# A change to a kernel

A Trainium2 kernel in raw Bass. Each change is traced through the code before it is run; then its result is given, and at the end why.

## The inputs

From the reference program:

~~~python
D_MODEL = 1024
BATCH = 1
SEQ = 2048
DEPTH = 2
DEC_BATCH = 8
DEC_SEQ = 8
PAST_LEN = 8192
PAGE_SIZE = 128
ATTN_HEADS = 8
KV_HEADS = 2
HEAD_DIM = 64
Q_PER_KV = ATTN_HEADS // KV_HEADS
ATTN_WIDTH = ATTN_HEADS * HEAD_DIM
KV_WIDTH = KV_HEADS * HEAD_DIM
WINDOW = 128
ROPE_THETA = 10000.0
HG_HEADS = 4
HG_DK = 128
HG_DV = 128
HG_KW = HG_HEADS * HG_DK
HG_VW = HG_HEADS * HG_DV
HG_CHUNK = 64
MIX_WIDTH = ATTN_WIDTH + HG_VW
IN_COLS = 2 * ATTN_WIDTH + 2 * KV_WIDTH + 2 * HG_KW + 2 * HG_VW
PLE_DIM = 256
DN_ALPHA = (2 * DEPTH) ** 0.25
DN_BETA = (8 * DEPTH) ** -0.25
NORM_EPS = 1e-5
NEG_INF = -1e30
kernel_name = 'hymba_swa_sink_hgrn2_deepnorm_decode_step'
_drawn_inputs = setup_inputs
def setup_inputs(seed: int = 0) -> dict:
    key = jax.random.key(seed)
    ks = jax.random.split(key, 20)
    cache_w = min(WINDOW, PAST_LEN)
    f32 = jnp.float32
    col_scale = jnp.concatenate([
        jnp.ones((ATTN_WIDTH + KV_WIDTH,), f32),
        jnp.full((KV_WIDTH,), DN_BETA, f32),
        jnp.ones((ATTN_WIDTH + 2 * HG_KW,), f32),
        jnp.full((HG_VW,), DN_BETA, f32),
        jnp.ones((HG_VW,), f32)])
    w_in = jax.random.normal(ks[7], (DEPTH, D_MODEL, IN_COLS), f32) * D_MODEL ** -0.5 * col_scale
    return {
        'x_prompt': jax.random.normal(ks[0], (BATCH, SEQ, D_MODEL), f32),
        'x_sample': jax.random.normal(ks[1], (DEC_BATCH, DEC_SEQ, D_MODEL), f32),
        'cache_k_win': jax.random.normal(ks[2], (DEPTH, DEC_BATCH, cache_w, KV_HEADS, HEAD_DIM), f32),
        'cache_v_win': jax.random.normal(ks[3], (DEPTH, DEC_BATCH, cache_w, KV_HEADS, HEAD_DIM), f32),
        'state_hgrn': 0.3 * jax.random.normal(ks[4], (DEPTH, DEC_BATCH, HG_HEADS, HG_DK, HG_DV), f32),
        'p_prompt': jax.random.normal(ks[5], (DEPTH, BATCH, SEQ, PLE_DIM), f32),
        'p_sample': jax.random.normal(ks[6], (DEPTH, DEC_BATCH, DEC_SEQ, PLE_DIM), f32),
        'w_in': w_in,
        'attn_sinks': 0.5 * jax.random.normal(ks[8], (DEPTH, ATTN_HEADS), f32),
        'attn_norm_g': 1.0 + 0.02 * jax.random.normal(ks[9], (DEPTH, ATTN_WIDTH), f32),
        'hg_lb_logits': 0.5 * jax.random.normal(ks[10], (DEPTH, HG_KW), f32),
        'hg_norm_g': 1.0 + 0.02 * jax.random.normal(ks[11], (DEPTH, HG_VW), f32),
        'w_out': jax.random.normal(ks[12], (DEPTH, MIX_WIDTH, D_MODEL), f32) * MIX_WIDTH ** -0.5 * DN_BETA,
        'ln_g': 1.0 + 0.02 * jax.random.normal(ks[13], (DEPTH, D_MODEL), f32),
        'ln_b': 0.02 * jax.random.normal(ks[14], (DEPTH, D_MODEL), f32),
        'w_ple_proj': jax.random.normal(ks[15], (DEPTH, PLE_DIM, D_MODEL), f32) * PLE_DIM ** -0.5,
        'w_ple_gate': jax.random.normal(ks[16], (DEPTH, D_MODEL, D_MODEL), f32) * D_MODEL ** -0.5,
    }
def setup_inputs(seed=0):
    import zlib
    import numpy as np
    out = dict(_drawn_inputs(seed))
    spreads = {}
    factors = {'attn_sinks': 8.0, 'attn_norm_g': 8.0, 'hg_norm_g': 8.0}
    for name, (base, spread) in spreads.items():
        noise = np.random.default_rng([zlib.crc32(name.encode()), seed]).standard_normal(out[name].shape)
        drawn = base * np.exp(spread * noise) if base else spread * noise
        out[name] = __import__('jax').numpy.asarray(drawn.astype(out[name].dtype))
    for name, factor in factors.items():
        out[name] = (out[name] * factor).astype(out[name].dtype)
    return out
~~~

## The kernel

This version passes the check below. Parts that the changes do not touch are left out, as marked.

~~~python
from contextlib import ExitStack
import numpy as np
import concourse.bass as bass
from concourse import mybir
F32 = mybir.dt.float32
F32R = mybir.dt.float32r
BF16 = mybir.dt.bfloat16
I32 = mybir.dt.int32
ALU = mybir.AluOpType
ACT = mybir.ActivationFunctionType
AX = mybir.AxisListType
P = 128
DEPTH = 2
D = 1024
KC = D // P
SEQ = 2048
DEC_BATCH, DEC_SEQ = 8, 8
DEC = DEC_BATCH * DEC_SEQ
NT = SEQ // P + 1
# ... lines 20 to 37 left out
LEVELS = (64, 32, 16, 8, 4, 2, 1)
NEAR = 32
NEAR_LEVELS = (16, 8, 4, 2, 1)
# ... lines 41 to 47 stand in the diff
    level_mm level_prod level_sub level_took ln_in logf_done lsig_done m_high m_in m_split max_done
    late_done mix_ps mix_st0 mix_st1 ms_done nmax_done normed o_done pT_act pT_dve pT_ps p_high p_in
    p_split ple_ps pnT_sb pv_done qT_sb qf_ps qkT_ps qkT_sb rden_done regrouped rope_mul rope_sum row_in
# ... lines 51 to 57 left out
    def __init__(self, sem, begun=0):
        self.sem, self.begun = sem, begun
    def at(self, value):
        return self.sem, value + self.begun
def following_phase(S, counts):
    return {n: Signal(signal.sem, signal.begun + counts.get(n, 0)) for n, signal in S.items()}
def wait(eng, signal, value):
    if not isinstance(value, int) or value > 0:
        eng.wait_ge(*signal.at(value))
def wait_apart(eng, passed, signal, value):
    eng.wait_ge(*signal.at(value))
    eng.sem_inc(passed.sem, 1)
# ... lines 70 to 81 left out
def counted(value, names):
    return {n: value for n in names.split()}
# ... lines 84 to 93 left out
RECURRENCE_COUNTS = {
    **counted(NT, "x_split x_high z_q z_f z_g z_v zqf_sb qf_ps act_abs act_exp act_ln qT_sb lsig_done kx_done bounds_done gap_done"),
# ... lines 96 to 102 stand in the diff
    **counted(NT, "m_high m_split mix_ps p_high p_split h_sum stats_done var_done ve_done rstd_done centred scaled h_done hT_ps"),
    **counted(NT, "h_high h_low gate_ps tanh_done ple_ps blend y_done"),
    **counted(16 * NT, "m_in row_in p_in"), "ln_in": 32, "y_st0": 16 * (PAIRS + 1), "y_st1": 16 * PAIRS,
    **counted(2 * KC + PC, "w_high w_split"), **counted(NT, "yT_ps yT_sb"), "yT_st": 16 * NT}
class Weights:
    def __init__(self, nc, name, chunks, cols, arrived, counts, rows, gain=lambda c: None, beside=(), apart=0):
        shape = [P, chunks, cols]
        self.chunks, self.arrived, self.counts, self.rows, self.gain = chunks, arrived, counts, rows, gain
        self.apart = apart
        if apart:
            self.sections = []
            with ExitStack() as space:
                for k, size in enumerate((apart, chunks - apart)):
                    shape = [P, size, cols]
                    with nc.sbuf_tensor(f"{name}_whole{k}", shape, F32) as whole:
# ... lines 118 to 121 left out
        with nc.sbuf_tensor(name + "_whole", shape, F32) as self.whole:
            pass
        with ExitStack() as space:
            self.low = space.enter_context(nc.sbuf_tensor(name + "_low", shape, F32R))
            self.high = space.enter_context(nc.sbuf_tensor(name + "_high", shape, F32R))
# ... lines 127 to 132 left out
    def parts(self, first, last):
        (_, low, high), start = (self.sections[0], 0) if last <= self.apart else (self.sections[1], self.apart)
        return high[:, first - start:last - start, :], low[:, first - start:last - start, :]
    def load(self, sp, dram, layer, first, last):
        for c in range(first, last):
            sp.dma_start(self.of(c)[0], self.rows(dram, layer, c)).then_inc(self.arrived[c], 16)
    def round(self, act, S, layer, c):
        act.wait_ge(self.arrived[c], self.counts(c, layer))
        whole, _, high = self.of(c)
        act.activation(high, whole, ACT.Copy,
                       scale=1.0 if self.gain(c) is None else self.gain(c)).then_inc(S["w_high"].sem, 1)
    def remainder(self, eng, S, c):
        whole, low, high = self.of(c)
        high = high.bitcast(F32)
# ... lines 147 to 165 left out
        self.raw = raw
        self.layer, self.dram, self.S, self.weights = layer, dram, S, weights
        self.xh, self.xl = ([weights.beside[f"{n}{k}"] for k in range(2)] for n in ("xh", "xl"))
        self.columns = {"q": slice(0, GW), "f": slice(GW, 2 * GW), "v": slice(2 * GW, 3 * GW), "g": slice(3 * GW, 4 * GW)}
        self.banks = {"q": self.Z[:, 0:512], "f": self.Z[:, 512:1024], "g": self.Z[:, 1024:1536], "v": self.Z[:, 1536:2048]}
        self.done = {"q": S["z_q"], "f": S["z_f"], "v": S["z_v"], "g": S["z_g"]}
    def load_x(self, sp, n):
        S = self.S
        sp.dma_start(self.raw[n][:, :, :], self.dram["xT0" if self.layer == 0 else "xT1"][token_tile(n)])\
            .then_inc((S["x_in0"], S["x_in1"])[n].sem, 16)
    def split_high(self, act, n):
        S = self.S
        act.wait_ge(*(S["x_in0"], S["x_in1"])[n].at(16))
        if n == 0:
            for q in range(4):
                part = act.activation(quarter(self.xh[0][:, :, :], q), strided(self.raw[0][:, :, :], q), ACT.Copy)
        else:
            part = act.activation(self.xh[n][:, :, :], self.raw[n][:, :, :], ACT.Copy)
        part.then_inc(S["x_high"].sem, 1)
    def split_low(self, eng, n):
        S = self.S
# ... lines 187 to 193 left out
        part.then_inc(S["x_split"].sem, 1)
    def project_high(self, pe, whats, c):
        S, w = self.S, self.weights
# ... lines 197 to 199 left out
        for what in whats:
# ... lines 201 to 203 left out
    def project_low(self, pe, whats, c):
        S, w = self.S, self.weights
        w.ready(pe, S, c)
        for what in whats:
            mm = pe.matmul(self.banks[what], self.xh[0][:, c, :], w.low[:, c, self.columns[what]], start=False, stop=(c == KC - 1))
            if c == KC - 1:
                mm.then_inc(self.done[what].sem, 1)
class OutputLead:
    def __init__(self, nc, layer, dram, S, weights, second):
        with nc.psum_tensor(f"o{layer}_MX", [P, D], F32) as self.MX, nc.psum_tensor(f"o{layer}_HT", [P, D], F32) as self.HT:
            pass
        with ExitStack() as space:
            def sb(name, shape, dt=F32):
                return space.enter_context(nc.sbuf_tensor(f"o{layer}_" + name, shape, dt))
            self.mraw = sb("mraw", [P, KC, P])
            mh, ml = (sb(f"{n}0", [P, KC, P], F32R) for n in ("mh", "ml"))
# ... lines 220 to 222 left out
            sb("between", [P, 24])
            self.xrow, self.ln_g, self.ln_b = sb("xrow", [P, D]), sb("ln_g", [P, D]), sb("ln_b", [P, D])
            self.mh, self.ml = ([a, sb(f"{n}1", [P, KC, P], F32R)] for n, a in (("mh", mh), ("ml", ml)))
# ... lines 226 to 229 left out
        self.layer, self.dram, self.S, self.weights = layer, dram, S, weights
        raw1, high1, low1 = second
        self.raw, self.high, self.low = (self.mraw, raw1), (mh, high1), (ml, low1)
    def load_m(self, sp, n):
        sp.dma_start(self.raw[n][:, :, :], self.dram["mixT"][n]).then_inc(self.S["m_in"].sem, 16)
# ... lines 235 to 238 left out
    def load_norm(self, sp):
        for to, name in ((self.ln_g, "ln_g"), (self.ln_b, "ln_b")):
# ... lines 241 to 250 stand in the diff
        act.activation(self.ph[:, :, :], self.praw[:, :, :], ACT.Copy).then_inc(self.S["p_high"].sem, 1)
# ... lines 252 to 255 left out
    def mix(self, pe, n, c):
        S, w = self.S, self.weights
        pe.wait_ge(*S["m_high"].at(n + 1))
        pe.wait_ge(*S["m_split"].at(n + 1))
        w.ready(pe, S, c)
        high, low = w.parts(0, KC)
# ... lines 262 to 265 left out
            mm.then_inc(S["mix_ps"].sem, 1)
class AttentionLead:
    def __init__(self, layer, dram, S, weights):
        self.layer, self.dram, self.S, self.weights = layer, dram, S, weights
        self.xh, self.xl = weights.beside["xh0"], weights.beside["xl0"]
    def load(self, sp, first, last):
        self.weights.load(sp, self.dram, self.layer, first, last)
    def round(self, act, first, last):
        for c in range(first, last):
            self.weights.round(act, self.S, self.layer, c)
    def remainder(self, dve, first, last):
        for c in range(first, last):
            self.weights.remainder(dve, self.S, c)
    def split_high(self, act, turned):
        act.activation(self.xh[:, :, :].rearrange("p c t -> p (c t)"), turned[:, :], ACT.Copy).then_inc(self.S["x_high"].sem, 1)
    def split_low(self, dve, turned):
        dve.wait_ge(*self.S["x_high"].at(1))
        dve.tensor_tensor(self.xl[:, :, :].rearrange("p c t -> p (c t)"), turned[:, :],
                          self.xh[:, :, :].bitcast(F32).rearrange("p c t -> p (c t)"), ALU.subtract)\
            .then_inc(self.S["x_split"].sem, 1)
def attention_phase(nc, block, layer, C, dram, S, weights, following, lead, given, prior):
    wh, wl = weights.high, weights.low
    with ExitStack() as ctx:
        def sb(name, shape, dt=F32):
            return ctx.enter_context(nc.sbuf_tensor(f"a{layer}_" + name, shape, dt))
        def ps(name, cols):
            return ctx.enter_context(nc.psum_tensor(f"a{layer}_" + name, [P, cols], F32))
        near = weights.beside
        xraw, xh, xl = ([near[f"{n}{k}"] for k in range(2)] for n in ("xraw", "xh", "xl"))
# ... lines 295 to 301 left out
        attnT, squared, per_row = sb("attnT", [P, 4, P]), sb("squared", [P, 4, P]), sb("per_row", [P, P])
# ... lines 303 to 316 left out
        Z = ps("Z", 1536)
# ... lines 318 to 326 left out
        own, before = slice(P, 2 * P), slice(0, P)
# ... lines 328 to 334 left out
            def store_mix(j, k):
                n = 2 * j + k
                sp.wait_ge(*S["uT_out"].at(n + 1))
                for s in range(KV):
                    for e in range(2):
                        of, to = slice(HD * s, HD * s + HD), slice(HD * e, HD * e + HD)
                        sp.dma_start(dram["mixT"][n - 1, to, 2 * s:2 * s + 2, :], mixT[k][of, e::2, :])\
                            .then_inc((S["mix_st0"], S["mix_st1"])[k].sem, 16)
# ... lines 343 to 404 left out
            def split_low(j, k):
                n = 2 * j + k
                pool.wait_ge(*S["x_high"].at(n + 1))
                wait(pool, S["z_g"], n - 1)
                pool.tensor_tensor(xl[k][:, :, :], xraw[k][:, :, :], xh[k][:, :, :].bitcast(F32),
                                   ALU.subtract).then_inc(S["x_split"].sem, 1)
# ... lines 411 to 449 left out
            def split_high(j, k):
                n = 2 * j + k
                act.wait_ge(*(S["x_in0"], S["x_in1"])[k].at(16 * j + 16))
                wait(act, S["z_g"], n - 1)
                act.activation(xh[k][:, :, :], xraw[k][:, :, :], ACT.Copy).then_inc(S["x_high"].sem, 1)
# ... lines 455 to 483 left out
                act.activation(kT[:, k, :], qkT[:, AW:QK], ACT.Copy).then_inc(S["qkT_sb"].sem, 1)
# ... lines 485 to 501 left out
                act.activation(squared[:, :, :], T[:, :], ACT.Square).then_inc(S["squared"].sem, 1)
# ... lines 503 to 540 left out
                           accum_out=ssq[:, :]).then_inc(S["squared"].sem, 1)
# ... lines 542 to 572 left out
        def _(dve):
# ... lines 574 to 592 left out
            def small_max(at, heads, sinks):
# ... lines 594 to 597 left out
                dve.tensor_tensor(sinkd[:, heads], nmax[:, heads], nsink[:, sinks], ALU.subtract)\
# ... lines 599 to 605 stand in the diff
                        else scores[:, heads, before]
# ... lines 607 to 680 left out
            dve.memset(v[1][:, :], 0.0).then_inc(S["zeroed"].sem, 1)
# ... lines 682 to 688 left out
                                     op0=ALU.is_ge, op1=ALU.add).then_inc(S["masks_done"].sem, 1)
            dve.wait_ge(*S["masks_done"].at(1))
            dve.tensor_scalar(sides[:, 1, :], sides[:, 0, :], -1.0, 1.0, ALU.mult, ALU.add).then_inc(S["masks_done"].sem, 1)
# ... lines 692 to 753 left out
        def _(pe):
# ... lines 755 to 795 left out
                t.then_inc(S["gT_ps"].sem, 1)
# ... lines 797 to 803 stand in the diff
                        for s in range(KV):
# ... lines 805 to 808 left out
                mm.then_inc(S["scores_done"].sem, 1)
# ... lines 810 to 863 left out
            mm.then_inc(S["scores_done"].sem, 1)
# ... lines 865 to 949 left out
def recurrence_phase(nc, block, layer, C, dram, S, weights, following, first_part, lead, given, prior):
    wh, wl = weights.high, weights.low
    with ExitStack() as ctx:
        def sb(name, shape, dt=F32):
            return ctx.enter_context(nc.sbuf_tensor(f"r{layer}_" + name, shape, dt))
        def ps(name, cols):
            return ctx.enter_context(nc.psum_tensor(f"r{layer}_" + name, [P, cols], F32))
# ... lines 957 to 959 left out
        xh, xl = first_part.xh, first_part.xl
# ... lines 961 to 977 left out
        Z, cols, banks = first_part.Z, first_part.columns, first_part.banks
# ... lines 979 to 982 left out
        NL = len(LEVELS)
# ... lines 984 to 990 left out
        def passed(n):
            return 0 if first(n) else NL * n + len(DEC_LEVELS) - NL
# ... lines 993 to 999 left out
        def _(sp):
# ... lines 1001 to 1003 left out
            def store_mix(n):
                sp.wait_ge(*S["uT_out"].at(n + 1))
                sp.dma_start(dram["mixT"][token_tile(n), :, GH:2 * GH, :], mixT[:, :, :]).then_inc(S["mix_st2"].sem, 16)
# ... lines 1007 to 1043 left out
            sp.wait_ge(*S["x_split"].at(NT))
            for k in range(2):
                sp.wait_ge(*sd_st[k].at(64))
# ... lines 1047 to 1065 stand in the diff
            sp.dma_start(dram["sp"][layer].rearrange("h k v -> k h v"), state[:, :, :]).then_inc(sd_st[0].sem, 16)
            store_mix(NT - 1)
        @block.gpsimd
        def _(pool):
            def split_low(n, k):
                pool.wait_ge(*S["x_high"].at(n + 1))
                wait(pool, S["z_v"], n - 1)
                pool.tensor_tensor(xl[k][:, :, :], xraw[:, :, :], xh[k][:, :, :].bitcast(F32),
                                   ALU.subtract).then_inc(S["x_split"].sem, 1)
            def level(n, l, h):
                i, at = l % 2, passed(n) + l
                pool.wait_ge(*S["level_exp"].at(at + 1))
                wait(pool, S["level_mm"], at - (1 if l else 0))
                for q_or_k, to, half in ((qT, qE[i][:, :, :].rearrange("p g (n t) -> p (g n) t", t=h), 1),
                                         (kT, halves(kE[i][:, :], h)[0], 0)):
                    op = pool.tensor_tensor(to, halves(flat(q_or_k), h)[half], halves(E[i][:, :], h)[half], ALU.mult)
                op.then_inc(S["level_prod"].sem, 1)
            def tile(n, levels):
# ... lines 1084 to 1090 left out
                if first(n):
                    pool.wait_ge(*S["ends_prod"].at(1))
                    pool.wait_ge(*S["zeroed"].at(2))
# ... lines 1094 to 1100 stand in the diff
            for zero in (near[:, :, :], A[:, :, :], kE[0][:, :], kE[1][:, :]):
# ... lines 1102 to 1104 left out
            pool.memset(resets[:, :, 0:1], 0.0).then_inc(S["zeroed"].sem, 1)
            pool.wait_ge(*prior["mix_st0"].at(64 * (PAIRS + 1)))
            pool.wait_ge(*prior["mix_st1"].at(64 * PAIRS))
            pool.wait_ge(*prior["win_st"].at(16 * (2 + 2 * DEC_BATCH + 2)))
            for zero in (u[:, :], kh[:, :, :]):
                pool.memset(zero, 0.0)
            pool.memset(ssq[:, :], 1.0).then_inc(S["zeroed"].sem, 1)
# ... lines 1112 to 1114 left out
            pool.memset(state[:, :, :], 0.0).then_inc(S["zeroed"].sem, 1)
# ... lines 1116 to 1122 left out
            with pool.Fori(2, PAIRS) as j:
# ... lines 1124 to 1126 left out
                tile(2 * j, LEVELS)
                split_low(2 * j + 2, 0)
# ... lines 1129 to 1138 stand in the diff
            def split_high(n, k):
                wait(act, S["x_in0"], 16 * n)
                wait(act, S["z_v"], n - 1)
                act.activation(xh[k][:, :, :], xraw[:, :, :], ACT.Copy).then_inc(S["x_high"].sem, 1)
            def copy_z(n):
                act.wait_ge(*S["z_f"].at(n + 1))
                wait(act, S["qf_ps"], n)
                act.activation(zqf[:, :, :], Z[:, 0:1024], ACT.Copy).then_inc(S["zqf_sb"].sem, 1)
# ... lines 1147 to 1171 left out
            def middle(n, levels, after=lambda l: None):
# ... lines 1173 to 1203 left out
                sq.then_inc(S["squared"].sem, 1)
# ... lines 1205 to 1234 left out
            def step(n, k, last=False):
# ... lines 1236 to 1251 stand in the diff
            step(1, 1)
            step(2, 0)
            with act.Fori(2, PAIRS) as j:
                step(2 * j - 1, 1)
# ... lines 1256 to 1271 stand in the diff
                dve.scalar_tensor_tensor(out=lsig[:, :, :].rearrange("p a c -> p (a c)"), in0=FG[:, :], scalar=0.0,
                                         in1=expo[:, :, :].rearrange("p a c -> p (a c)"), op0=ALU.min,
                                         op1=ALU.subtract).then_inc(S["lsig_done"].sem, 1)
                dve.wait_ge(*S["lsig_done"].at(n + 1))
                wait(dve, S["ends_prod"], n)
                wait(dve, S["diag_ps"], n)
# ... lines 1278 to 1287 left out
                                           C["log_lb"][:, g:g + 1], ALU.add, ALU.max)
# ... lines 1289 to 1294 stand in the diff
                wait(dve, S["ends_exp"], n)
                if first(n):
# ... lines 1297 to 1304 left out
            def sub_level(n, l, h):
                first, second = halves(flat(G), h)
# ... lines 1307 to 1311 left out
            def take_level(n, l, h, visited):
                src = level_bank(l)
                if h >= NEAR:
                    dve.wait_ge(*S["level_mm"].at(passed(n) + visited))
# ... lines 1316 to 1318 left out
                else:
                    mask = C["near"][:, NEAR_LEVELS.index(h), :].rearrange("p (n t) -> p n t", t=h)\
# ... lines 1321 to 1336 stand in the diff
                    sample_rows(sample)
                NLEV = len(levels)
                for l, h in enumerate(levels):
# ... lines 1340 to 1356 left out
                if first(n):
                    g8 = flat(G).rearrange("p (b t) -> p b t", t=DEC_SEQ)
                    dve.tensor_tensor(flat(kh).rearrange("p (b t) -> p b t", t=DEC_SEQ),
                                      g8[:, :, DEC_SEQ - 1:DEC_SEQ].to_broadcast([P, GW // DEC_SEQ, DEC_SEQ]), g8,
                                      ALU.subtract).then_inc(S["khx_done"].sem, 1)
                else:
                    wait(dve, S["khT_ps"], n)
# ... lines 1364 to 1369 stand in the diff
                dve.wait_ge(*S["update_ps"].at(n + 1))
# ... lines 1371 to 1385 left out
                    .then_inc(S["rows_done"].sem, 1)
# ... lines 1387 to 1393 left out
                op.then_inc(S["sd_done"].sem, 1)
# ... lines 1395 to 1404 left out
            scan.then_inc(S["dec_sum"].sem, 1)
# ... lines 1406 to 1411 left out
            def step(n, k, sample=None):
                middle(n, k, LEVELS, sample=sample)
                front(n + 1, 1 - k)
            step(1, 1)
            step(2, 0)
            for n in range(UPDATES, UPDATES + DEC_BATCH):
                step(n, n % 2, n - UPDATES)
            with dve.Fori(6, PAIRS) as j:
# ... lines 1420 to 1428 stand in the diff
        def _(pe):
            sem = {"q": S["z_q"], "f": S["z_f"], "v": S["z_v"], "g": S["z_g"]}
            used = {"q": S["qT_sb"], "f": S["kx_done"], "v": S["v_copied"], "g": S["gate_done"]}
            def project(n, k, what, first=0, last=KC):
                if first == 0:
                    pe.wait_ge(*S["x_split"].at(n + 1))
                    pe.wait_ge(*S["x_high"].at(n + 1))
                    if what == "q" and isinstance(n, int) and n == 1:
                        pe.wait_ge(*S["zqf_sb"].at(1))
                    else:
                        wait(pe, used[what], n)
# ... lines 1440 to 1445 stand in the diff
                pe.wait_ge(*S["zqf_sb"].at(n + 1))
                to = O if first(n) else banks["q"]
                for g in range(GH):
                    pe.transpose(fT[:, g, :], zqf[:, 1, g * P:(g + 1) * P], C["ident"][:, :])
                for g in range(GH):
                    t = pe.transpose(to[:, g * P:(g + 1) * P], zqf[:, 0, g * P:(g + 1) * P], C["ident"][:, :])
                t.then_inc(S["qf_ps"].sem, 1)
            def transpose_u(n):
                pe.wait_ge(*S["u_done"].at(n + 1))
                for g in range(GH):
                    t = pe.transpose(M[:, g * P:(g + 1) * P], u[:, g * P:(g + 1) * P], C["ident"][:, :])
                t.then_inc(S["uT_ps"].sem, 1)
            def level(n, l, h, sample=None):
# ... lines 1459 to 1475 left out
                mm.then_inc(S["level_mm"].sem, 1)
            def diagonal(n):
                wait(pe, S["uT_out"], n)
                for g in range(GH):
                    for r in range(0, P, NEAR):
                        mm = pe.matmul(M[r:r + NEAR, g * NEAR:(g + 1) * NEAR], kT[:, g, r:r + NEAR], qT[:, g, r:r + NEAR],
                                       start=True, stop=True)
                mm.then_inc(S["diag_ps"].sem, 1)
            def transpose_kh(n):
                pe.wait_ge(*S["ends_prod"].at(n + 1))
                pe.wait_ge(*S["near_done"].at(n + 1))
                for g in range(GH):
                    t = pe.transpose(M[:, g * P:(g + 1) * P], kh[:, g, :], C["ident"][:, :])
                t.then_inc(S["khT_ps"].sem, 1)
# ... lines 1490 to 1511 left out
                mm.then_inc(S["sd_mm"].sem, 1)
# ... lines 1513 to 1554 left out
                            mm.then_inc(S["sd_read"].sem, 1)
                        elif late_ones and g == GH - 2 and b == 3:
                            mm.then_inc(S["sd_read"].sem, 1)
# ... lines 1558 to 1582 left out
            for n in range(UPDATES, UPDATES + DEC_BATCH):
                step(n, n % 2, n - UPDATES)
            with pe.Fori(6, PAIRS) as j:
# ... lines 1586 to 1617 stand in the diff
    with ExitStack() as ctx:
        def ps(name):
            return ctx.enter_context(nc.psum_tensor(f"o{layer}_" + name, [P, D], F32))
        first = first_part
        mraw, mh, ml, praw, ph, pl, xrow, hb = first.mraw, first.mh, first.ml, first.praw, first.ph, first.pl, first.xrow, first.hb
# ... lines 1623 to 1626 left out
        MX, HT, GT, PL = first_part.MX, first_part.HT, ps("GT"), ps("PL")
        stored = (S["y_st0"], S["y_st1"])
        @block.sync
        def _(sp):
            def load_m(n):
                wait(sp, S["m_split"], n)
                sp.dma_start(mraw[:, :, :], dram["mixT"][tile_of(n)]).then_inc(S["m_in"].sem, 16)
# ... lines 1634 to 1649 left out
            def step(n, k):
                load_row(n + 2)
                load_p(n + 2)
                store_y(n, k)
                load_m(n + 3)
                if not (isinstance(n, int) and n == 0):
                    store_yT(n - 1)
# ... lines 1657 to 1680 left out
        def _(pool):
            def split_m(n, k):
                pool.wait_ge(*S["m_high"].at(n + 1))
                wait(pool, S["mix_ps"], n - 1)
                pool.tensor_tensor(ml[k][:, :, :], mraw[:, :, :], mh[k][:, :, :].bitcast(F32), ALU.subtract)\
                    .then_inc(S["m_split"].sem, 1)
            def split_p(n):
                pool.wait_ge(*S["p_high"].at(n + 1))
                wait(pool, S["ple_ps"], n)
                pool.tensor_tensor(pl[:, :, :], praw[:, :, :], ph[:, :, :].bitcast(F32), ALU.subtract)\
# ... lines 1691 to 1697 stand in the diff
            def affine(n, k):
# ... lines 1699 to 1701 left out
                pool.tensor_tensor(hb[k][:, :], hb[k][:, :], ln_b[:, :], ALU.add).then_inc(S["h_done"].sem, 1)
# ... lines 1703 to 1709 stand in the diff
                if not (isinstance(n, int) and n == 0):
                    split_m(n + 2, k)
                root(n + 1)
                affine(n + 1, 1 - k)
                split_p(n + 1)
# ... lines 1715 to 1724 left out
        def _(act):
            def split_m(n, k):
                act.wait_ge(*S["m_in"].at(16 * n + 16))
                wait(act, S["mix_ps"], n - 1)
                act.activation(mh[k][:, :, :], mraw[:, :, :], ACT.Copy).then_inc(S["m_high"].sem, 1)
# ... lines 1730 to 1733 left out
            def high_h(n):
                act.wait_ge(*S["hT_ps"].at(n + 1))
                wait(act, S["gate_ps"], n)
                act.activation(hh[:, :, :], HT[:, :], ACT.Copy).then_inc(S["h_high"].sem, 1)
# ... lines 1738 to 1741 left out
            def copy_yT(n):
                if not more:
                    return
# ... lines 1745 to 1751 stand in the diff
            for c in range(KC + 6, weights.chunks):
                weights.round(act, S, layer, c)
            def step(n, split=None):
                high_h(n)
                if split is not None:
                    split_m(*split)
                if not (isinstance(n, int) and n == 0):
                    copy_yT(n - 1)
                gate_tanh(n)
                split_p(n + 1)
# ... lines 1762 to 1789 left out
        def _(dve):
            def add_row(n, k, mixed=MX):
                dve.wait_ge(*S["mix_ps"].at(n + 1))
# ... lines 1793 to 1798 left out
            def norm(n, k):
                dve.wait_ge(*S["h_sum"].at(n + 1))
# ... lines 1801 to 1807 stand in the diff
                dve.tensor_scalar(hb[k][:, :], hb[k][:, :], mv[:, 0:1], rstd[:, 0:1], ALU.subtract, ALU.mult)\
# ... lines 1809 to 1831 left out
            def step(n, k):
                low_h(n)
                add_row(n + 1, 1 - k)
                norm(n + 1, 1 - k)
                embed(n, k)
# ... lines 1837 to 1846 left out
            if more:
                lead.remainder(dve, 4, 5)
                lead.split_low(dve, HT)
                lead.remainder(dve, 5, KC)
# ... lines 1851 to 1859 stand in the diff
                                       stop=(c == chunks - 1 and a is low))
                return mm
            halves = (slice(0, 512), slice(512, 1024))
            def mix(n, half, k):
                if half == 0:
                    pe.wait_ge(*S["m_high"].at(n + 1))
                    pe.wait_ge(*S["m_split"].at(n + 1))
                    wait(pe, S["h_sum"], 1 if isinstance(n, int) and n == 2 else n)
                mm = product((MX, halves[half]), mh[k], ml[k], mixing, KC)
                if half == 1:
                    mm.then_inc(S["mix_ps"].sem, 1)
# ... lines 1871 to 1903 left out
            def step(n, k, mixes=True):
# ... lines 1905 to 1910 left out
                    turn_y(n - 1, 1 - k)
# ... lines 1912 to 1919 stand in the diff
                pe.wait_ge(*S["w_split"].at(KC + c + 1))
                for half in halves:
# ... lines 1922 to 1924 left out
            pe.wait_ge(*S["w_split"].at(weights.chunks))
# ... lines 1926 to 1936 left out
class Constants:
    def __init__(self, C, dram, S, sb):
        self.C, self.dram, self.S = C, dram, S
        self.logits, self.top, self.e = sb("logits", [P, DEPTH, GH]), sb("c_top", [P, GH]), sb("c_e", [P, DEPTH, GH])
        self.total, self.inverse, self.lb = sb("total", [P, GH]), sb("inverse", [P, GH]), sb("lb", [P, GH])
        self.rest, self.first = sb("rest", [P, GH]), sb("first", [P, GH])
        self.bounds, self.none = sb("bounds", [P, DEPTH, 2, GH]), sb("none", [P, DEPTH, GH])
        self.done = 0
    def load(self, act):
        C, dram, S = self.C, self.dram, self.S
        act.dma_start(C["ident"][:, :], dram["ident"][:, :]).then_inc(S["const_in"].sem, 16)
        act.dma_start(C["sinks"][:, :, :], dram["sinks"][:, :, :]).then_inc(S["const_in"].sem, 16)
        act.dma_start(self.logits[:, :, :], dram["logits"][:, :, :]).then_inc(S["const_in"].sem, 16)
    def load_masks(self, sp):
        C, dram, S = self.C, self.dram, self.S
# ... lines 1952 to 1958 left out
            sp.dma_start(C["diagonal"][rows, :], dram["diagonal"][rows, rows]).then_inc(S["gains_in"].sem, 16)
# ... lines 1960 to 1978 left out
        e, total, first, lb, rest = self.e, self.total, self.first, self.lb, self.rest
# ... lines 1980 to 2002 left out
def program(nc, dram):
    with ExitStack() as ctx:
        def sb(name, shape, dt=F32):
            return ctx.enter_context(nc.sbuf_tensor(name, shape, dt))
        S = semaphores(nc, ctx, SEMAPHORES)
# ... lines 2008 to 2037 left out
        S = following_phase(S, {"gains_in": 12 * 16})
# ... lines 2039 to 2067 left out
    levels = np.zeros((P, len(LEVELS), P // 2), np.int32)
# ... lines 2069 to 2077 left out
        lead, cols = prompt.shape[:-2], prompt.shape[-1]
# ... lines 2079 to 2123 left out
~~~

## The check

Each version is built for the chip and then run in the instruction-level simulator with its race detector on. The run must end, and the outputs must be finite and agree with the reference within bounds. A version can fail by a data race, a semaphore race, a deadlock, NaN or inf, wrong values, a read of memory that it has not written, or a refusal by the build. The simulator fills memory that was never written with NaN and refuses most reads of bytes that still belong to an earlier tile.

## Change 1, to the kernel above

~~~diff
--- before.py
+++ after.py
@@ -41,7 +41,7 @@
 DEC_LEVELS = (4, 2, 1)
 UPDATES = 3
 SEMAPHORES = """
-    dec_sum pool_passed dve_passed pe_passed masks_done
+    dec_sum passed low_read masks_done
     A_done act_abs act_exp act_ln blend bounds_done kc_in centred const_dve const_exp const_in
     den_done diag_ps ends_exp ends_prod exp_done gains_in gap_done gap_exp gap_ln gate_done gate_ps
     hT_ps h_done h_high h_low h_sum k_exp kcT_ps kcT_sb khT_ps khT_sb khx_done kx_done level_exp
@@ -96,7 +96,7 @@
     **counted(NT, "gap_exp gap_ln logf_done sum_done sig_done gate_done k_exp v_copied khx_done ends_exp ends_prod near_done"),
     **counted(NT, "A_done khT_ps khT_sb diag_ps o_done update_ps squared ms_done rstd_done normed u_done uT_ps uT_out state_done"),
     **counted(len(LEVELS) * (NT - 1) + len(DEC_LEVELS), "level_sub level_exp level_prod level_mm level_took"),
-    **counted(DEC_BATCH, "rows_done sd_mm sd_done sd_read"), **counted(1, "dec_sum late_done"), "zeroed": 3,
+    **counted(DEC_BATCH, "rows_done sd_mm sd_done sd_read"), **counted(1, "dec_sum late_done low_read"), "zeroed": 3,
     **counted(96, "sd_in0 sd_in1"), **counted(32, "sd_in2 sd_in3"), "sd_st0": 80, "sd_st1": 64, "gains_in": 16, "mix_st2": 16 * NT,
     "x_in0": 16 * (NT - 1), "x_in1": 16, "w_high": KC, "w_split": KC}
 OUTPUT_COUNTS = {
@@ -241,10 +241,12 @@
             sp.dma_start(to[:, :], self.dram[name][self.layer].partition_broadcast(P)).then_inc(self.S["ln_in"].sem, 16)
     def split_high(self, act, n):
         act.wait_ge(*self.S["m_in"].at(16 * n + 16))
-        act.activation(self.high[n][:, :, :], self.raw[n][:, :, :], ACT.Copy).then_inc(self.S["m_high"].sem, 1)
+        wait(act, self.S["mix_ps"], n - 1)
+        act.activation(self.high[n % 2][:, :, :], self.raw[n % 2][:, :, :], ACT.Copy).then_inc(self.S["m_high"].sem, 1)
     def split_low(self, pool, n):
         pool.wait_ge(*self.S["m_high"].at(n + 1))
-        pool.tensor_tensor(self.low[n][:, :, :], self.raw[n][:, :, :], self.high[n][:, :, :].bitcast(F32), ALU.subtract)\
+        wait(pool, self.S["mix_ps"], n - 1)
+        pool.tensor_tensor(self.low[n % 2][:, :, :], self.raw[n % 2][:, :, :], self.high[n % 2][:, :, :].bitcast(F32), ALU.subtract)\
             .then_inc(self.S["m_split"].sem, 1)
     def split_p_high(self, act):
         act.wait_ge(*self.S["p_in"].at(16))
@@ -599,7 +601,7 @@
                     .then_inc(S["sinkd_done"].sem, 1)
             def row_max(j, k):
                 n = 2 * j + k
-                wait_apart(dve, S["dve_passed"], S["scores_done"], n + 1)
+                wait_apart(dve, S["passed"], S["scores_done"], n + 1)
                 for s in range(KV):
                     heads = slice(4 * s, 4 * s + 4)
                     beyond = never[:, :].unsqueeze(1).to_broadcast([P, 4, P]) if isinstance(n, int) and n == 1 \
@@ -797,7 +799,7 @@
             def score(j, k):
                 n = 2 * j + k
                 wait(pe, S["exp_done"], KV * n)
-                wait_apart(pe, S["pe_passed"], S["qkT_sb"], n + 1)
+                wait_apart(pe, S["passed"], S["qkT_sb"], n + 1)
                 first_key = P if k == 0 else 0
                 for i in range(4):
                     for r in (0, 64):
@@ -1047,19 +1049,21 @@
             sp.wait_ge(*S["gains_in"].at(16))
             sp.wait_ge(*S["mix_st2"].at(16 * (NT - 3)))
             lead.load_m(sp, 0)
-            store_mix(NT - 3)
             sp.wait_ge(*S["z_v"].at(NT - 1))
             lead.load_m(sp, 1)
+            sp.wait_ge(*S["low_read"].at(1))
+            following.load(sp, dram, layer, 0, KC)
+            store_mix(NT - 3)
             sp.wait_ge(*S["z_v"].at(NT))
-            following.load(sp, dram, layer, 0, following.chunks // 2)
+            following.load(sp, dram, layer, KC, KC + 2)
             sp.wait_ge(*S["qf_ps"].at(NT))
             sp.wait_ge(*S["sum_done"].at(NT))
             lead.load_row(sp)
             lead.load_p(sp)
             sp.wait_ge(*lead.S["m_split"].at(1))
             sp.dma_start(lead.mraw[:, :, :], lead.dram["mixT"][2]).then_inc(lead.S["m_in"].sem, 16)
+            following.load(sp, dram, layer, KC + 2, following.chunks)
             store_mix(NT - 2)
-            following.load(sp, dram, layer, following.chunks // 2, following.chunks)
             sp.wait_ge(*S["gate_done"].at(NT))
             lead.load_norm(sp)
             sp.wait_ge(*S["state_done"].at(NT))
@@ -1094,7 +1098,7 @@
                     pool.tensor_copy(late[:, :, DEC_SEQ:], later_half(qG)).then_inc(S["late_done"].sem, 1)
             def root(n):
                 wait(pool, S["u_done"], n)
-                wait_apart(pool, S["pool_passed"], S["squared"], n + 1)
+                wait_apart(pool, S["passed"], S["squared"], n + 1)
                 pool.tensor_scalar(ms[:, :], ssq[:, :], 1.0 / DK, EPS, ALU.mult, ALU.add).then_inc(S["ms_done"].sem, 1)
                 pool.wait_ge(*S["ms_done"].at(n + 1))
                 pool.tensor_tensor(rstd[:, :], ms[:, :], C["neg_half"][:, 0:GH], ALU.pow).then_inc(S["rstd_done"].sem, 1)
@@ -1129,10 +1133,11 @@
                 root(2 * j)
             tile(NT - 2, LEVELS)
             lead.split_low(pool, 0)
+            lead.split_low(pool, 1)
             root(NT - 2)
-            lead.split_low(pool, 1)
             tile(NT - 1, LEVELS)
             lead.split_p_low(pool)
+            lead.split_low(pool, 2)
             root(NT - 1)
         @block.scalar
         def _(act):
@@ -1236,16 +1241,20 @@
                 def after(l):
                     if l == 1 and last:
                         lead.split_high(act, 0)
-                    elif l == 6 and last:
-                        lead.split_high(act, 1)
                     elif l == 1:
                         split_high(n + 2, k)
                     if l == 5:
                         copy_z(n + 1)
+                        if last:
+                            following.round(act, lead.S, layer, 0)
+                            following.round(act, lead.S, layer, 1)
                 middle(n, LEVELS, after)
                 front_log(n + 1)
                 gather(n)
                 copy_khT(n)
+                if last:
+                    following.round(act, lead.S, layer, 2)
+                    lead.split_high(act, 1)
                 front_exp(n + 1)
                 squares(n)
                 copy_v(n + 1)
@@ -1256,16 +1265,20 @@
                 step(2 * j, 0)
             n = NT - 1
             step(n - 1, 1, True)
-            following.round(act, lead.S, layer, 0)
-            middle(n, LEVELS, lambda l: following.round(act, lead.S, layer, l + 1))
+            following.round(act, lead.S, layer, 3)
+            def rounds(l):
+                if l < 4:
+                    following.round(act, lead.S, layer, l + 4)
+            middle(n, LEVELS, rounds)
+            lead.split_p_high(act)
+            lead.split_high(act, 2)
             gather(n)
-            lead.split_p_high(act)
             copy_khT(n)
             squares(n)
             copy_uT(n)
         @block.vector
         def _(dve):
-            def front(n, k):
+            def front(n, k, between=lambda: None):
                 dve.wait_ge(*S["act_ln"].at(n + 1))
                 wait(dve, S["kx_done"], n)
                 wait(dve, S["gate_done"], n)
@@ -1289,6 +1302,7 @@
                 op.then_inc(S["bounds_done"].sem, 1)
                 dve.wait_ge(*S["bounds_done"].at(n + 1))
                 dve.tensor_tensor(expo[:, 0, :], expo[:, 0, :], expo[:, 1, :], ALU.subtract).then_inc(S["gap_done"].sem, 1)
+                between()
                 dve.wait_ge(*S["gap_ln"].at(n + 1))
                 dve.tensor_tensor(lsig[:, 0, :], expo[:, 1, :], expo[:, 0, :], ALU.add).then_inc(S["logf_done"].sem, 1)
                 dve.wait_ge(*S["logf_done"].at(n + 1))
@@ -1321,16 +1335,16 @@
                         .unsqueeze(1).to_broadcast([P, GH, NEAR // (2 * h), h])
                     if l:
                         dve.wait_ge(*S["level_took"].at(passed(n) + l))
-                    wait_apart(dve, S["dve_passed"], S["level_mm"], passed(n) + visited)
+                    wait_apart(dve, S["passed"], S["level_mm"], passed(n) + visited)
                     op = dve.copy_predicated(near[:, :, :].rearrange("p g (n s t) -> p g n s t", s=2, t=h)[:, :, :, 1, :], mask,
                                              src[:, 0:GH * NEAR // 2].rearrange("p (g n t) -> p g n t", g=GH, t=h))
                 op.then_inc(S["level_took"].sem, 1)
             def take_near(n, levels):
                 dve.wait_ge(*S["level_took"].at(passed(n) + len(levels)))
-                wait_apart(dve, S["dve_passed"], S["diag_ps"], n + 1)
+                wait_apart(dve, S["passed"], S["diag_ps"], n + 1)
                 dve.copy_predicated(near[:, :, :], C["diagonal"][:, :].unsqueeze(1).to_broadcast([P, GH, NEAR]),
                                     M[:, 0:GH * NEAR].rearrange("p (g t) -> p g t", g=GH)).then_inc(S["near_done"].sem, 1)
-            def middle(n, k, levels, after=lambda l: None, sample=None):
+            def middle(n, k, levels, after=lambda l: None, sample=None, taken_two=lambda: None):
                 second = isinstance(n, int) and n == 1
                 dve.wait_ge(*S["sum_done"].at(n + 1))
                 if sample is not None:
@@ -1364,6 +1378,8 @@
                     dve.tensor_tensor(kh[:, :, :], G[:, :, P - 1:P].to_broadcast([P, GH, P]), G[:, :, :],
                                       ALU.subtract).then_inc(S["khx_done"].sem, 1)
                 for l in range(NLEV - 3 if NLEV > 3 else 0, NLEV):
+                    if l == NLEV - 1:
+                        taken_two()
                     take_level(n, l, levels[l], min(l // 2 * 2 + 2, NLEV))
                 take_near(n, levels)
             def new_state(n):
@@ -1420,9 +1436,15 @@
                 step(2 * j - 1, 1)
                 step(2 * j, 0)
             n = NT - 1
-            step(n - 1, 1)
-            middle(n, 0, LEVELS, lambda l: following.remainder(dve, lead.S, l))
-            following.remainder(dve, lead.S, NL)
+            def first_two():
+                following.remainder(dve, lead.S, 0)
+                following.remainder(dve, lead.S, 1)
+            middle(n - 1, 1, LEVELS, taken_two=first_two)
+            front(n, 0, lambda: following.remainder(dve, lead.S, 2))
+            def remainders(l):
+                if l < 5:
+                    following.remainder(dve, lead.S, l + 3)
+            middle(n, 0, LEVELS, remainders)
             new_state(n)
             gated(n, 0)
         @block.tensor
@@ -1440,6 +1462,21 @@
                 c = cols[what]
                 mm = split_products(pe, banks[what], xh[k], xl[k], wh[:, :, c], wl[:, :, c],
                                     range(first, last), first == 0, last == KC)
+                if last == KC:
+                    mm.then_inc(sem[what].sem, 1)
+            def project_low(n, k, what):
+                if what == "q":
+                    pe.wait_ge(*S["x_split"].at(n + 1))
+                    pe.wait_ge(*S["x_high"].at(n + 1))
+                pe.wait_ge(*used[what].at(n))
+                for c in range(KC):
+                    mm = pe.matmul(banks[what], xh[k][:, c, :], wl[:, c, cols[what]], start=(c == 0), stop=False)
+                return mm
+            def project_high(n, k, what, first=0, last=KC):
+                for c in range(first, last):
+                    for x in (xh[k], xl[k]):
+                        mm = pe.matmul(banks[what], x[:, c, :], wh[:, c, cols[what]], start=False,
+                                       stop=(c == KC - 1 and x is xl[k]))
                 if last == KC:
                     mm.then_inc(sem[what].sem, 1)
             def transpose_qf(n):
@@ -1586,32 +1623,58 @@
                 step(2 * j - 1, 1)
                 step(2 * j, 0)
             n = NT - 1
-            step(n - 1, 1)
+            later = (n, 0)
+            for what in "qfvg":
+                mm = project_low(*later, what)
+            mm.then_inc(S["low_read"].sem, 1)
+            project_high(*later, "q", 0, 2)
+            level(n - 1, 0, LEVELS[0])
+            level(n - 1, 1, LEVELS[1])
+            project_high(*later, "q", 2, KC)
+            project_high(*later, "f", 0, 3)
+            transpose_u(n - 2)
+            level(n - 1, 2, LEVELS[2])
+            level(n - 1, 3, LEVELS[3])
+            project_high(*later, "f", 3, KC)
+            project_high(*later, "g", 0, 2)
+            level(n - 1, 4, LEVELS[4])
+            level(n - 1, 5, LEVELS[5])
+            project_high(*later, "g", 2, 4)
+            transpose_qf(n)
+            project_high(*later, "g", 4, KC)
+            level(n - 1, 6, LEVELS[6])
+            diagonal(n - 1)
+            project_high(*later, "v")
+            transpose_kh(n - 1)
+            output_and_update(n - 1)
             pe.wait_ge(*S["qT_sb"].at(NT))
             pe.wait_ge(*S["kx_done"].at(NT))
-            lead.mix(pe, 0, 0)
+            for c in range(4):
+                lead.mix(pe, 0, c)
             level(n, 0, LEVELS[0])
             level(n, 1, LEVELS[1])
             transpose_u(n - 1)
+            lead.mix(pe, 0, 4)
+            lead.mix(pe, 0, 5)
+            level(n, 2, LEVELS[2])
+            level(n, 3, LEVELS[3])
+            lead.mix(pe, 0, 6)
+            lead.mix(pe, 0, 7)
             pe.wait_ge(*S["gate_done"].at(NT))
             pe.wait_ge(*S["v_copied"].at(NT))
+            level(n, 4, LEVELS[4])
+            level(n, 5, LEVELS[5])
             lead.mix(pe, 1, 0)
-            lead.mix(pe, 0, 1)
             lead.mix(pe, 1, 1)
-            for l in (2, 4):
-                level(n, l, LEVELS[l])
-                level(n, l + 1, LEVELS[l + 1])
-                for c in (l, l + 1):
-                    lead.mix(pe, 0, c)
-                    lead.mix(pe, 1, c)
             level(n, 6, LEVELS[6])
             diagonal(n)
-            lead.mix(pe, 0, NL - 1)
+            lead.mix(pe, 1, 2)
+            lead.mix(pe, 1, 3)
             transpose_kh(n)
-            lead.mix(pe, 1, NL - 1)
+            lead.mix(pe, 1, 4)
             output_and_update(n)
-            lead.mix(pe, 0, NL)
-            lead.mix(pe, 1, NL)
+            for c in range(5, KC):
+                lead.mix(pe, 1, c)
             transpose_u(n)
 def output_phase(nc, block, layer, C, dram, S, weights, lead, first_part, prior):
     more = layer < DEPTH - 1
@@ -1691,7 +1754,7 @@
                     .then_inc(S["p_split"].sem, 1)
             def root(n):
                 wait(pool, S["centred"], n)
-                wait_apart(pool, S["pool_passed"], S["var_done"], n + 1)
+                wait_apart(pool, S["passed"], S["var_done"], n + 1)
                 pool.tensor_scalar(ve[:, :], mv[:, 1:2], 1.0, EPS, ALU.mult, ALU.add).then_inc(S["ve_done"].sem, 1)
                 pool.wait_ge(*S["ve_done"].at(n + 1))
                 pool.tensor_tensor(rstd[:, :], ve[:, :], C["neg_half"][:, 0:1], ALU.pow).then_inc(S["rstd_done"].sem, 1)
@@ -1703,7 +1766,6 @@
             root(0)
             pool.wait_ge(*S["ln_in"].at(32))
             pool.wait_ge(*prior["mix_st2"].at(16 * NT))
-            split_m(2, 0)
             pool.wait_ge(*prior["sd_st0"].at(80))
             affine(0, 0)
             def step(n, k):
@@ -1745,7 +1807,6 @@
                 act.wait_ge(*S["yT_ps"].at(n + 1))
                 wait(act, S["yT_st"], 16 * n)
                 act.activation(yT[:, :, :], HT[:, :], ACT.Copy).then_inc(S["yT_sb"].sem, 1)
-            split_m(2, 0)
             for c in range(KC, KC + 6):
                 weights.round(act, S, layer, c)
             high_h(0)
@@ -1801,7 +1862,7 @@
                 for i in range(2):
                     op = dve.bn_stats(stats[:, i, :], hb[k][:, i * 512:(i + 1) * 512])
                 op.then_inc(S["stats_done"].sem, 1)
-                wait_apart(dve, S["dve_passed"], S["stats_done"], n + 1)
+                wait_apart(dve, S["passed"], S["stats_done"], n + 1)
                 dve.bn_aggr(mv[:, :], stats[:, :, :]).then_inc(S["var_done"].sem, 1)
                 dve.wait_ge(*S["var_done"].at(n + 1))
                 dve.wait_ge(*S["rstd_done"].at(n + 1))
@@ -1851,9 +1912,9 @@
         @block.tensor
         def _(pe):
             mixing, gating, embedding = (weights.parts(*chunks) for chunks in ((0, KC), (KC, 2 * KC), (2 * KC, 2 * KC + PC)))
-            def product(out, high, low, parts, chunks):
+            def product(out, high, low, parts, chunks, first=0, last=None):
                 wh, wl = parts
-                for c in range(chunks):
+                for c in range(first, chunks if last is None else last):
                     for a, b in ((high, wh), (high, wl), (low, wh)):
                         w = b[:, c, out[1]]
                         mm = pe.matmul(out[0][:, out[1]], a[:, c, :], w, start=(c == 0 and a is high and b is wh),
@@ -1912,8 +1973,9 @@
                 gate(n)
                 ple(n)
             mix(2, 0, 0)
+            product((MX, halves[1]), mh[0], ml[0], mixing, KC, 0, 4)
             turn_h(0, 0)
-            mix(2, 1, 0)
+            product((MX, halves[1]), mh[0], ml[0], mixing, KC, 4, KC).then_inc(S["mix_ps"].sem, 1)
             pe.wait_ge(*S["h_high"].at(1))
             pe.wait_ge(*S["h_low"].at(1))
             for c in range(KC):
~~~

### Trace

1. The hunks, in order.
- Semaphores: `pool_passed`, `dve_passed` and `pe_passed` become one `passed`; `low_read` is new, counted 1.
- `OutputLead.split_high`/`split_low`: index `n % 2` and a wait on `mix_ps`, for a new n = 2.
- `wait_apart` calls renamed.
- Recurrence `sp`: `store_mix(NT - 3)` moves below `load_m(1)`; chunks 0..7 of the next weights load after `low_read`; the other loads are re-cut.
- Pool tail: `split_low(1)` earlier, `split_low(2)` added.
- Act tail: rounds 0..2 inside step 15, `split_high(1)` later, `split_high(2)` added.
- Dve tail: `between` and `taken_two` hooks for remainders.
- PE: `project_low`/`project_high` and a hand-written last part.
- Output phase: `split_m(2, 0)` dropped on Pool and Act; `product` gets a range.

2. `passed`. `wait_apart` ends in `eng.sem_inc(passed.sem, 1)`. Three engines now increment one semaphore. Can a wait be met by the wrong engine? No printed line waits on `S["passed"]`, so there is no wait to confuse.

3. `low_read`. `for what in "qfvg"` issues 8 low matmuls per bank, and the last, on g, carries the increment. The Trainium skill states that matmuls complete in program order, so at 1 every read of `wl` has ended. The low tensor is allocated first: 8 chunks of 2048 fp32 columns, 64 KiB. If section 0 of the next weights is 8 chunks of 1024 columns as whole/low plus high, it is 32 + 32 = 64 KiB, the same size. The placement lines 118 to 121 are left out, but the sizes agree with rounding into it while `wh` is still read. Chunks 8 and up still wait for `z_v` at 17.

4. Accumulation. `project_low` starts a bank with `start=(c == 0)`, and `project_high` continues with `start=False`, finishing at c = 7 on `xl`. Does something clear the bank between? Between them come levels, `transpose_u` and `diagonal` to M and `transpose_qf(16)`, which writes `fT` and `banks["q"]` after `zqf_sb` at 17, when q and f are finished. Nothing printed touches f, g or v with a start in between; the bank lines of `level` are left out.

5. Rounds against remainders, tile 15. Act rounds 0 and 1 at l = 5 after `copy_z(16)`, which needs `z_f` 17. PE finishes f before `level(15, 4)`, so that wait does not depend on later Act work. Dve's `first_two` sits before the last take and needs `w_high` 2. Round 2 comes after `copy_khT(15)`, and Dve's `between` in `front(16)` takes it. Act reaches it after `front_log(16)`, and the matching `act_ln` precedes. No cycle.

6. Mixes, tile 16. PE wants chunks 0..3 before `level(16, 0)`: remainder 3 is issued at l = 0 and round 3 before the middle. Chunks 4, 5 are wanted before level 2: remainders at l = 1, 2. The subtraction at l = 2 needs E[0] freed by product 0, which needs no level 2 matmul. Chunks 6, 7 come at l = 3, 4; the l = 4 subtraction needs product 2, whose `level_mm` wait is one short of its own index and met by levels 0 and 1. This closes.

7. Tile 2 early. `split_high(2)` waits `m_in` 48 and `mix_ps` 1, and writes `high[0]`. `mix_ps` 1 follows `lead.mix(pe, 0, 7)`, so reads of `mh[0]` are over. `split_low(2)` waits `m_high` 3 and `mix_ps` 1. The DMA of tile 2 into `mraw` follows `m_split` 1, the end of the readers of tile 0. The output phase's `product` over 0..4 and 4..8 keeps `start` at c = 0 and `stop` at c = 7, and takes the `mix_ps` increment on its last matmul. The removed `split_m(2, 0)` is replaced one for one, so the counts stay.

8. `m_in` is one semaphore for three DMAs. Who waits? `split_high(act, 0)` waits 16, (1) waits 32, (2) waits 48. The new `sp` order is:
`lead.load_m(sp, 0)`
`sp.wait_ge(*S["z_v"].at(NT - 1))`
`lead.load_m(sp, 1)`.
Is the second DMA issued only after the first's wait was met? `z_v` at 16 means v of tiles 0..15 projected, which PE does before tile 15's levels. Act's `split_high(0)` runs in step(15) at l = 1. No link goes from that wait, or from the first DMA's completion, to `z_v` 16. So both DMAs can be in flight while Act waits for 16.

9. Did the old order close that? `store_mix(NT - 3)` stood between and waits `S["uT_out"].at(n + 1)` with n = 14. That tile's `transpose_u` feeds Act's copy. In the tail PE issues `transpose_u(n - 2)` after `level(15, 1)`, whose product needs Act's `level_exp` of l = 1; Act's hook at l = 1 is `split_high(0)`. The line placing Act's copy of tile 14 is left out, but it depends on work after that exponential, so the hook most likely precedes it. Old `sp` therefore appears to issue tile 1's DMA only after Act had passed `m_in` 16. The move takes that away.

10. Does the DMA queue order close it? The Trainium skill's DMA page says completion is not FIFO per issuing engine, and that two DMAs in flight on one semaphore let early completions of the second fill the count of the first. With 9 of 16 increments of tile 0 and 7 of tile 1, the wait of 16 passes with part of `mraw` not landed. Parts of the rest of the code keep separate semaphores for overlapping streams (`x_in0`/`x_in1`, `y_st0`/`y_st1`, one `arrived` per chunk).

11. Same question for 32 and tile 2's DMA. `sp` first waits `sum_done` at 17, whose Dve chain needs `gap_ln` of tile 16. Act's `split_high(1)` comes before `front_exp(16)`. If `gap_ln` is issued there, as its dependence on `gap_done` suggests, the third DMA is ordered after the wait of 32; the body is left out. The wait of 48 has no later competitor, since the output phase's next load waits `m_split` 3.

12. Weighing. Weight overlay, accumulation, queue order and tile 2's buffers hold on the printed lines. The first fault is on `m_in`: a wait for 16 that increments of two unordered DMAs can meet, present on every schedule as a missing order. The unseen place of Act's copy of tile 14 matters only to the old version. The forecast is a semaphore race, with a pass left open if the detector counts same-queue DMAs as ordered.

Verdict before the run: it fails with a semaphore race (chance of passing: 30 in 100).

### Result

The version failed with a semaphore race.

~~~text
SemaphoreRace: Activation (I-3464) waits for semaphore $147 m_in >= 16, which can be met by SP (I-2672) (incremented it to 16) and also by SP (I-2674) (incremented it to 32): on hardware the wait may pass after either.
~~~

## Trying a fix

Steps 8 to 10 found it: I-3464 is `split_high(act, 0)` waiting `m_in` 16; I-2672 and I-2674 are the DMAs of tiles 0 and 1. SP must see `m_high` 1 before the second. Step 11's order for 32 rests on left-out lines, so `m_high` 2 guards the third.

~~~diff
--- before.py
+++ after.py
@@ -1051,4 +1051,5 @@
             lead.load_m(sp, 0)
             sp.wait_ge(*S["z_v"].at(NT - 1))
+            sp.wait_ge(*lead.S["m_high"].at(1))
             lead.load_m(sp, 1)
             sp.wait_ge(*S["low_read"].at(1))
@@ -1062,4 +1063,5 @@
             lead.load_p(sp)
             sp.wait_ge(*lead.S["m_split"].at(1))
+            sp.wait_ge(*lead.S["m_high"].at(2))
             sp.dma_start(lead.mraw[:, :, :], lead.dram["mixT"][2]).then_inc(lead.S["m_in"].sem, 16)
             following.load(sp, dram, layer, KC + 2, following.chunks)
~~~

Each later DMA now follows Act's split, hence its wait for 16 or 32. Act reaches `split_high(0)` before any round needs the weights SP loads afterwards, and `split_high(1)` needs only chunks 0 to 2, already issued, so no cycle appears. No count or buffer changes. The remaining risk is a second fault behind this one, in the weight overlay or the left-out level banks. Chance of passing: 77 in 100.

The patched version passed the check.

The run confirms that both guards build and end without deadlock; the patched version was not run on a chip. They add more order than needed: `m_in` at 16 before the second load would do, whereas `m_high` at 1 also waits for Act's split, so that load no longer overlaps it. No part of the change is taken back. Whether the `m_high` 2 guard was needed rests on left-out lines.

## Why change 1 failed

The DMA page of the Trainium skill gives the rule that decides the case: two DMAs in flight on one semaphore can fill each other's counts. In the passing kernel `store_mix(NT - 3)` stood between the two loads, and its wait for `uT_out` at 15 likely came after Act's `m_in` wait; the line that places tile 14's copy is left out. A chip is exposed too, since Act could read part of `mraw` before it lands (not run).

The trace in hindsight. The forecast was right. Step 8 decided it by finding no link from Act's wait or the first load's completion to `z_v` 16; step 10 supplied the rule. One loose phrase, in step 6: "needs product 2, whose `level_mm` wait is one short of its own index and met by levels 0 and 1". Product l waits `at - (1 if l else 0)`, so product 2 waits for one level beyond `passed(n)`, and level 0 alone meets it. The conclusion there stands. Steps 3, 4, 9 and 11 leaned on left-out lines: placement, bank choice, Act's copy of tile 14, and `front_exp`. The patched version settles 3 and 4 for the simulator. It does not settle step 11, since its `m_high` 2 guard orders the third load whatever `front_exp` does. Step 9's account of the old order remains likely; it takes PE's order of `transpose_u(n - 2)` after `level(15, 1)` from lines that the change adds, while the body of the old PE `step` is left out.

To carry over. When a wait, or work that contains one, is moved from between two DMAs that increment one semaphore, check whether that wait was what kept the second from being issued before the first's count was met.
